# A change to a kernel

A Trainium2 kernel in raw Bass. Each change is traced through the code before it is run; then its result is given, and at the end why.

## The inputs

From the reference program:

~~~python
D_MODEL = 1024
BATCH = 1
SEQ = 256
DEPTH = 1
DEC_BATCH = 8
DEC_SEQ = 4
PAST_LEN = 1024
PAGE_SIZE = 128
NSA_HEADS = 8
NSA_KV_HEADS = 2
NSA_GROUP = NSA_HEADS // NSA_KV_HEADS
NSA_DH = 64
CMP_BLOCK = 32
CMP_STRIDE = 16
CMP_HIDDEN = 128
SLC_BLOCK = 64
SLC_TOPK = 16
WINDOW = 512
Q_BLOCK = 128
HG_HEADS = 4
HG_DK = 128
HG_DV = 128
HG_CHUNK = 64
N_EXPERTS = 32
TOP_K = 4
D_EXPERT = D_MODEL
SWIGLU_LIMIT = 7.0
SWIGLU_ALPHA = 1.702
EPS = 1e-6
NEG_INF = -1e30
FORCE_SCORE = 1e4
Q_W = NSA_HEADS * NSA_DH
KV_W = NSA_KV_HEADS * NSA_DH
NSA_GATE_W = 3 * NSA_HEADS
HG_QK_W = HG_HEADS * HG_DK
HG_V_W = HG_HEADS * HG_DV
SPLIT_SIZES = (Q_W, KV_W, KV_W, KV_W, KV_W, KV_W, KV_W, NSA_GATE_W, HG_QK_W, HG_QK_W, HG_V_W, HG_V_W, D_MODEL, D_MODEL)
IN_W = sum(SPLIT_SIZES)
kernel_name = 'nsa_hgrn2_gated_moe_decode_step'
~~~

The reference program's inputs, by name, type and shape:

~~~text
x_prompt: float32 [1, 256, 1024]
x_sample: float32 [8, 4, 1024]
c_prompt: float32 [1, 1024]
c_sample: float32 [8, 1024]
cache_cmp: float32 [1, 80, 128, 2, 2, 64]
cache_sel: float32 [1, 80, 128, 2, 2, 64]
state_win: float32 [1, 8, 512, 2, 2, 64]
state_hgrn: float32 [1, 8, 4, 128, 128]
page_table: int32 [8, 8]
w_ada: float32 [1, 1024, 6144]
b_ada: float32 [1, 6144]
norm_mix_pre: float32 [1, 1024]
norm_mix_post: float32 [1, 1024]
norm_ffn_pre: float32 [1, 1024]
norm_ffn_post: float32 [1, 1024]
w_in: float32 [1, 1024, 5400]
cmp_pe: float32 [1, 2, 32, 64]
cmp_w1: float32 [1, 2, 2048, 128]
cmp_w2: float32 [1, 2, 128, 64]
hg_lb_logits: float32 [2, 512]
hg_norm: float32 [1, 128]
w_branch_a: float32 [1, 512, 1024]
w_branch_b: float32 [1, 512, 1024]
w_out: float32 [1, 1024, 1024]
w_router: float32 [1, 1024, 32]
b_router: float32 [1, 32]
w_up: float32 [1, 32, 1024, 2048]
b_up: float32 [1, 32, 2048]
w_down: float32 [1, 32, 1024, 1024]
b_down: float32 [1, 32, 1024]
~~~

## The kernel

This version passes the check below. Parts that the changes do not touch are left out, as marked.

~~~python
from contextlib import ExitStack
import numpy as np
import concourse.bass as bass
from concourse import mybir
F32 = mybir.dt.float32
I32 = mybir.dt.int32
U32 = mybir.dt.uint32
ALU = mybir.AluOpType
ACT = mybir.ActivationFunctionType
AX = mybir.AxisListType.X
P = 128
D = 1024
KD = D // P
TP, NB, TS = 256, 8, 4
NS = NB * TS
PAST, PAGE = 1024, 128
NPG = PAST // PAGE
G, R, DH, H = 2, 4, 64, 8
WIN = 512
NCMP = PAST // 16 - 1
NCMP_P = TP // 16 - 1
HH, DK = 4, 128
E, TOPK = 32, 4
# ... lines 24 to 33 left out
ROWS = (P, P, NS)
SLOT = 64
CMAX = E + (TOPK * (TP + NS) - E) // SLOT
NCHUNK = CMAX + 1
EMPTY = 8192.0
NRES = TOPK * (TP + NS)
# ... lines 40 to 120 left out
        before = [s for s in after_ if s in todo]
# ... lines 122 to 173 left out
        for n, (s, (engine, us, before)) in enumerate(todo.items()):
# ... lines 175 to 193 left out
def build(nc, A, O):
    with ExitStack() as ctx:
        arena_w = 53200
        arena = ctx.enter_context(nc.sbuf_tensor("arena", [P, arena_w], F32))
        banks = [ctx.enter_context(nc.psum_tensor(f"bank{i}", [P, 512], F32)) for i in range(8)]
        sems = {}
        def S(name):
            name = STEP_OF[name][0] if name in STEP_OF else name
            if name not in sems:
                sems[name] = ctx.enter_context(nc.semaphore(name))
            return sems[name]
        def after(eng, name):
            eng.wait_ge(S(name), STEP_OF[name][1])
# ... lines 207 to 212 left out
        def view(a, n, *shape):
            v = arena[:, a:a + n]
            if len(shape) == 2:
                v = v.rearrange("p (a b) -> p a b", b=shape[1])
            elif len(shape) == 3:
                v = v.rearrange("p (a b c) -> p a b c", b=shape[1], c=shape[2])
            elif len(shape) == 4:
                v = v.rearrange("p (a b c d) -> p a b c d", b=shape[1], c=shape[2], d=shape[3])
            return v
# ... lines 222 to 225 left out
        ident = C("ident")
# ... lines 227 to 236 left out
        tab = take(3 * E).bitcast(I32)
        rowu = take(12).bitcast(U32)
        empty = take(P)[:, 0:1]
# ... lines 240 to 250 left out
        ss = tiny(4)
# ... lines 252 to 268 left out
        sq2 = tiny(6).rearrange("p (a b) -> p a b", b=2)
        wst = tiny(1)
        wts = tiny(12).rearrange("p (a b) -> p a b", b=4)
# ... lines 272 to 324 left out
        results = slots[0:NRES].rearrange("r (v c) -> (r v) c", v=2)
# ... lines 326 to 331 left out
        def link(eng, key, ins):
            order[key] += 1
            ins.then_inc(S(f"own_{key}"), 1)
            eng.wait_ge(S(f"own_{key}"), order[key])
# ... lines 336 to 374 left out
        dks = [ftake(D, 8, P) for _ in range(2)]
        dqs = [ftake(P, 8, 16) for _ in range(2)]
# ... lines 377 to 409 left out
        scr_at = fr["at"]
# ... lines 411 to 421 left out
        gt, up, aT, yc, xr, sg = (view(low + 512 * i, 512) for i in range(6))
# ... lines 423 to 427 left out
        xcT = ftake(512, KD, SLOT)
        bias = ftake(512)
        oneslot = ftake(3 * SLOT, 3, SLOT)
        slot_of = ftake(3 * NCHUNK, 3, NCHUNK)
        wdiag = ftake(NS)
        dense = ftake(3 * E, 3, E)
        assert fr["at"] <= mod_rows_at + 4 * D
        routed = n_t + 3 * D
        assert ring_at - routed >= 2 * D and ring_at + 7 * 2 * D <= wo_at and CONSTS["chunk0"][0] + NCHUNK <= x_at - 2 * D
        places = [ring_at + 4 * D * i for i in range(8)] + [x_at - 2 * D, spare]
        ring = [view(a, 4 * D) for a in places]
        R_ = len(ring)
        end_at = ring_at + 2 * 4 * D
        assert not {n % R_ for n in range(PIECES - 6, PIECES)} & {2, 3, 4, 5}
# ... lines 442 to 456 stand in the diff
        cmp_rows = A["cache_cmp"][0].rearrange("n (p s) k g d -> (n p) (s k g d)", s=8)
        sel_rows = A["cache_sel"][0].rearrange("n (p s) k g d -> (n p) (s k g d)", s=8)
        def tokens_of(b, q, g):
# ... lines 460 to 466 left out
        def _(sp):
            sp.dma_start(ctab[:, 0:FIRST], A["const"][:, 0:FIRST]).then_inc(S("ld_const0"), 16)
            sp.dma_start(pt8[0:NPG], A["page_table"].rearrange("b n -> n b"), allow_slow_non_contiguous=True).then_inc(S("ld_pt8"), 16)
            sp.dma_start(c9[0:1], A["c_prompt"]).then_inc(S("ld_c"), 16)
            sp.dma_start(c9[1:1 + NB], A["c_sample"]).then_inc(S("ld_c"), 16)
            sp.dma_start(pe_rows[0:32].rearrange("s (v d) -> s v d", v=2), A["cmp_pe"][0].rearrange("v s d -> s v d")
                         ).then_inc(S("ld_pe"), 16)
            sp.dma_start(brow[0:16], A["b_ada"][0, 0:2 * D].rearrange("(n c) -> n c", c=P)).then_inc(S("ld_pe"), 16)
            sp.dma_start(brow[16:24], A["norm_mix_pre"][0].rearrange("(n c) -> n c", c=P)).then_inc(S("ld_pe"), 16)
            for v in range(2):
                sp.dma_start(w1[DH * v:DH * v + DH], A["cmp_w1"][0, v].rearrange("(s d) h -> d s h", d=DH)).then_inc(S("ld_w1"), 16)
            sp.dma_start(w2, A["cmp_w2"][0].rearrange("v h d -> h v d")).then_inc(S("ld_w1"), 16)
# ... lines 479 to 487 left out
            sp.dma_start(x[:, 0:2], A["x_prompt"][0].rearrange("(i p) d -> p i d", p=P)).then_inc(S("ld_x"), 16)
            sp.dma_start(x[0:NS, 2], A["x_sample"].rearrange("b t d -> (b t) d")).then_inc(S("ld_x"), 16)
# ... lines 490 to 492 left out
            sp.dma_start(ctab[:, FIRST:], A["const"][:, FIRST:]).then_inc(S("ld_const"), 16)
            for j in range(4):
                src = A["b_ada"][0].rearrange("(n j c) -> j n c", j=4, c=P)[j, 4:12]
                sp.dma_start(bada[32 * j:32 * j + 32], src.unsqueeze(0).broadcast_to([32, 8, P])).then_inc(S("ld_bada"), 16)
            for i in range(3, len(SLABS)):
# ... lines 498 to 505 left out
                if i in (9, 11, 13):
                    b = i - 9
                    sp.wait_ge(S("pre_ps"), 2)
                    sp.dma_start(arena[:, gates_at + 1024 * b:gates_at + 1024 * (b + 2)].rearrange("p (b c) -> p b c", b=2),
                                 A["state_win"][0, b:b + 2].rearrange("b (p s) k g d -> p b (s k g d)", s=4)).then_inc(S("ld_win"), 16)
            sp.wait_ge(S("mod_v"), 12)
            sp.dma_start(arena[:, kept:kept + 2 * 1024].rearrange("p (b c) -> p b c", b=2),
                         A["state_win"][0, 6:8].rearrange("b (p s) k g d -> p b (s k g d)", s=4)).then_inc(S("ld_win2"), 16)
# ... lines 514 to 525 left out
            sp.dma_start(wr, A["w_router"][0].rearrange("(k p) e -> p k e", p=P)).then_inc(S("ld_wr"), 16)
            sp.dma_start(br, A["b_router"][0:1].broadcast_to([P, E])).then_inc(S("ld_wr"), 16)
            after(sp, "mod_w")
            sp.dma_start(lb, A["hg_lb_logits"][0:1].broadcast_to([P, 512])).then_inc(S("ld_hg"), 16)
            sp.dma_start(oml, A["hg_lb_logits"][1:2].broadcast_to([P, 512])).then_inc(S("ld_hg"), 16)
            sp.wait_ge(S("pv_ps"), 3)
            sp.dma_start(hgn, A["hg_norm"][0:1].broadcast_to([P, P])).then_inc(S("ld_hgn"), 16)
# ... lines 533 to 537 left out
            for j in range(min(NGATE, len(INSIDE) + 2)):
                load_gate(j)
                if j == 5:
                    sp.dma_start(O[7][0, :, 0:WIN - TS].rearrange("b t k g d -> b (t k g d)"),
                                 A["state_win"][0, :, TS:WIN].rearrange("b t k g d -> b (t k g d)")).then_inc(S("st_out"), 16)
            sp.wait_ge(S("ohT_ps"), 2)
            sp.wait_ge(S("state"), 2)
            sp.dma_start(s0, A["state_hgrn"][0].rearrange("b h k v -> k (b h) v")).then_inc(S("ld_s0"), 16)
# ... lines 546 to 554 left out
            def load_branch(k):
# ... lines 556 to 559 left out
                else:
                    sp.dma_start(wbr[k], A["w_branch_b"][0, P * (k - 4):P * (k - 4) + P]).then_inc(S("ld_wa"), 16)
# ... lines 562 to 578 left out
            sp.dma_start(arena[:, wo_at:wo_at + 8 * D].rearrange("p (k n) -> p k n", n=D),
                         A["w_out"][0].rearrange("(k p) n -> p k n", p=P)).then_inc(S("ld_wo"), 16)
            w_up, w_down = A["w_up"][0], A["w_down"][0]
# ... lines 582 to 591 left out
            for n in range(R_):
                if n == 3:
                    sp.wait_ge(S("out_ps"), 5)
                    sp.wait_ge(S("h2"), 1)
                    for r in range(4):
                        sp.dma_start(bias[32 * r:32 * r + E], A["b_up"][0][:, 512 * r:512 * r + 512]).then_inc(S("ld_bias"), 16)
                if n == 5:
                    sp.wait_ge(S("y1"), 5)
                    sp.dma_start(xd[0:TP].rearrange("(i p) d -> p i d", p=P), x[:, 0:2]).then_inc(S("st_state"), 16)
                    sp.dma_start(xd[TP:TP + NS], x[0:NS, 2]).then_inc(S("st_state"), 16)
# ... lines 602 to 606 left out
            after(sp, "tab")
            for n in range(R_, PIECES):
                e, q = (n - R_) // 6, (n - R_) % 6
                if q == 0:
# ... lines 611 to 622 stand in the diff
            sp.dma_start(xl[:, 0:2], xd[0:TP].rearrange("(i p) d -> p i d", p=P)).then_inc(S("ld_x"), 16)
            sp.dma_start(xl[0:NS, 2], xd[TP:TP + NS]).then_inc(S("ld_x"), 16)
            for n in range(4):
                i, half = n // 2, slice(512 * (n % 2), 512 * (n % 2) + 512)
# ... lines 627 to 633 left out
        def _(pe):
# ... lines 635 to 639 left out
            for k in range(KD):
                last = nc.tensor.transpose(banks[7][:, 32 * k:32 * k + 32], sc32[0:32, P * k:P * k + P], ident[0:32, 0:32])
            last.then_inc(S("sct_ps"), 1)
            pe.wait_ge(S("ld_pe"), 48)
            nc.tensor.transpose(banks[4][:, 0:32], pe_rows[0:32], ident[0:32, 0:32])
            nc.tensor.transpose(banks[4][:, 64:88], brow[0:24], ident[0:24, 0:24]).then_inc(S("peT_ps"), 1)
            def rows_to_hT(i):
# ... lines 647 to 652 left out
                for k in range(KD):
                    last = nc.tensor.transpose(banks[6 + k // 4][:, (k % 4) * P:(k % 4) * P + ROWS[i]],
                                               h_rows[0:ROWS[i], P * k:P * k + P], ident[0:ROWS[i], 0:ROWS[i]])
# ... lines 656 to 929 left out
            for n in range(2):
                nc.tensor.transpose(to_ring("out", n)[:, 0:P], o_ev[:, n], ident).then_inc(S("tr_ps"), 1)
# ... lines 932 to 944 left out
            def probabilities_T(u, t):
# ... lines 946 to 949 left out
                for r in range(R):
                    last = nc.tensor.transpose(banks[2][0:n, P * r:P * r + P], sP[u % 2][:, r, P * t:P * t + n], ident)
                last.then_inc(S("ppT_ps"), 1)
            def values_of(u):
# ... lines 954 to 958 left out
                for t in range(tiles):
                    for g in range(G):
                        if branch:
                            o = OFF[("vs", "vw")[branch - 1]] + DH * g
                            val = z[:, t, o:o + DH]
                        else:
                            val = vcb[0:NCMP_P, NB, DH * g:DH * g + DH]
                        last = mm(banks[3][DH * g:DH * g + DH, 256 * rp:256 * rp + 256], val, pTp[u % 2][0:n, t, 2 * g:2 * g + 2],
                                  start=branch == 0 and rp == 0, stop=branch == 2 and rp == 1 and t == tiles - 1)
                last.then_inc(S("p_pv"), 1)
            def hgrn_inputs(i):
                r = ROWS[i]
# ... lines 971 to 978 left out
                for h in range(HH):
# ... lines 980 to 982 left out
                    nc.tensor.transpose(b1[:, o], zc(i, "hq", 512)[:, c], ident[0:r, 0:r])
                    last = nc.tensor.transpose(b2[:, o], zc(i, "hf", 512)[:, c], ident[0:r, 0:r])
                last.then_inc(S("hg_ps"), 1)
            def hgrn_attention(i, h):
                if h == 0:
                    pe.wait_ge(S("hg_cp"), i + 1)
                if h:
# ... lines 990 to 996 stand in the diff
                pe.wait_ge(S("att"), HH * i + h + 1)
                last = mm(banks[5][:, c], att, zc(i, "hi", 512)[:, c], start=True, stop=i == 0)
                if i:
                    last = mm(banks[5][:, c], qe[:, h], state[:, h], start=False, stop=True)
                last.then_inc(S("o_ps"), 1)
            def hgrn_keys_back(i):
                pe.wait_ge(S("kd"), i + 1)
                for h in range(HH):
                    last = nc.tensor.transpose(banks[6][:, P * h:P * h + P], dks[0][:, h], ident)
# ... lines 1006 to 1013 left out
            outs_before = [sum(place_of[("out", (i,))] < place_of[("gates", (j, 0))] for i in range(2)) for j in INSIDE] + [2] * len(LEFT)
            gates_before = [sum(place_of[("gates", (j, 0))] < place_of[("out", (i,))] for j in INSIDE) for i in range(2)] + [NGATE]
            def gate_block(j, half):
# ... lines 1017 to 1022 left out
                for k in range(4 * half, 4 * half + 4):
                    last = mm(banks[7][:, 0:TP + NS], gate_piece[j % 2][:, k], hT[:, k], start=k == 0, stop=k == KD - 1)
                if half:
                    last.then_inc(S("gate_ps"), 1)
            def hgrn_out(i, src):
                r = ROWS[i]
# ... lines 1029 to 1033 left out
                for h in range(HH):
                    last = nc.tensor.transpose(banks[7][:, P * h:P * h + r], src[0:r, h], ident[0:r, 0:r])
# ... lines 1036 to 1153 left out
            for k in range(KD):
                for j in range(4):
                    last = mm(banks[5][32 * j:32 * j + 32, 0:256], mT[:, k, TP:TP + NS], wo[k][:, 256 * j:256 * j + 256],
# ... lines 1157 to 1183 left out
            def dispatch(first=False):
                for n, i in enumerate(ORDER):
                    if first and n == 2:
                        pe.wait_ge(S("h2"), 3)
                    for s in range(2):
                        last = mm(banks[5][SLOT * s:SLOT * s + SLOT, :], oneslot[0:ROWS[i], i], h2r[0:ROWS[i], i, 512 * s:512 * s + 512],
                                  start=n == 0, stop=n == 2)
                last.then_inc(S("xr_ps"), 1)
            def chunk_T():
# ... lines 1193 to 1198 stand in the diff
            mm(banks[4][:, 3 * E:4 * E], nchT[0:E], C("stri", E)[:, 0:E], start=True, stop=True)
            mm(banks[4][:, 4 * E:5 * E], nchT[0:E], C("tri", E)[:, 0:E], start=True, stop=True).then_inc(S("base_ps"), 1)
            pe.wait_ge(S("xr"), 1)
            chunk_T()
            after(pe, "tab")
            pe.wait_ge(S("ld_bias"), 64)
            for e in range(E):
                before = pe.value_load(tab[0:1, E + e:E + e + 1], min_val=0, max_val=CMAX)
# ... lines 1207 to 1212 stand in the diff
                           bias[32 * r:32 * r + E, :], start=True, stop=False)
                    for q in range(8):
                        n = 6 * e + q // 2
                        if q % 2 == 0:
                            pe.wait_ge(S(f"ld_piece{n % R_}"), 16 * (n // R_) + 16)
                        for part in range(2):
                            for s in range(2):
                                at = 2 * D * (q % 2) + D * part + 512 * s
# ... lines 1221 to 1234 stand in the diff
                    for k in range(4):
                        last = nc.tensor.transpose(banks[(3, 6)[k // 2]][:, P * (k % 2):P * (k % 2) + P], up_fours[:, k], ident)
                        if k % 2:
# ... lines 1238 to 1240 left out
                    pe.wait_ge(S("yc"), c)
                    for q in range(8, 12):
# ... lines 1243 to 1247 left out
                        for v in range(2):
                            f = 2 * (q - 8) + v
                            lhs = aT[:, P * (f % 4) + SLOT * (f // 4):P * (f % 4) + SLOT * (f // 4) + SLOT]
                            for s in range(2):
                                at = 2 * D * (q % 2) + D * v + 512 * s
                                last = mm(banks[4][SLOT * s:SLOT * s + SLOT, :], lhs, ring[n % R_][:, at:at + 512],
                                          start=f == 0, stop=f == 7)
# ... lines 1255 to 1289 stand in the diff
            act.wait_ge(S("ld_c"), 32)
            after(act, "zeroed")
            fn(sc32[0:1 + NB], c9[0:1 + NB], ACT.Silu).then_inc(S("silu_c"), 1)
            def root_mean_square(i, seq):
                r = ROWS[i]
                act.wait_ge(S("ss"), seq + 1)
                fn(rt_[0:r, i:i + 1], ss[0:r, i:i + 1], ACT.Sqrt, bias=eps_t[0:r], scale=1.0 / D).then_inc(S("rms"), 1)
            def hT_out(i):
                act.wait_ge(S("hT_ps"), i + 1)
                for v in range(2):
                    last = nc.scalar.copy(hT[:, 4 * v:4 * v + 4, P * i:P * i + ROWS[i]],
                                          banks[6 + v][:].rearrange("p (k t) -> p k t", k=4)[:, :, 0:ROWS[i]])
                last.then_inc(S("hT"), 1)
            for b in range(NB):
                for q in (0, 2):
                    act.wait_ge(S("pair_ps"), 4 * b + q + 1)
                    nc.scalar.copy(tokens_of(b, q, 0), groups_of(banks[q], 0))
                    nc.scalar.copy(tokens_of(b, q, 1), groups_of(banks[q], 1)).then_inc(S(f"pair_out{q}"), 1)
# ... lines 1308 to 1318 left out
            nc.scalar.copy(kcT[:, 0:NB * NCMP], banks[7][:, 0:NB * NCMP]).then_inc(S("comp_a"), 1)
# ... lines 1320 to 1360 left out
            def keys_out(what, b, half):
# ... lines 1362 to 1365 left out
                nc.scalar.copy(kTb[b % 2][:, 512 * half:512 * half + 512], bank[:]).then_inc(S("tr"), 1)
# ... lines 1367 to 1379 left out
            nc.scalar.copy(kcT[:, NB * NCMP:NC_ALL], banks[4][:, 160:160 + NCMP_P]).then_inc(S("own_a"), 1)
# ... lines 1381 to 1398 left out
            for i in range(2):
# ... lines 1400 to 1402 left out
                nc.scalar.copy(kT[:, :, P * i:P * i + P], bank[:, 0:256].rearrange("p (n t) -> p n t", n=2)).then_inc(S("tr"), 1)
# ... lines 1404 to 1408 left out
            nc.scalar.copy(o_ev[:, 0], banks[0][:, 0:P]).then_inc(S("oS"), 1)
# ... lines 1410 to 1425 left out
            def probs_T_out(u, t):
# ... lines 1427 to 1430 left out
                nc.scalar.copy(pTp[u % 2][0:n, t], banks[2][0:n, :].rearrange("p (r t) -> p r t", r=R)).then_inc(S("ppT"), 1)
# ... lines 1432 to 1448 left out
            def hgrn_inputs_out(i):
# ... lines 1450 to 1456 left out
                nc.scalar.copy(hkT, banks[6][:].rearrange("p (h t) -> p h t", h=HH)).then_inc(S("hg_cp"), 1)
                act.wait_ge(S("hg_cp"), i + 1)
                fn(ebT, bT, ACT.Exp).then_inc(S("ebT"), 1)
            def hgrn_decays(i, h):
                act.wait_ge(S("hd"), HH * i + h + 1)
                fn(dks[h % 2], dks[h % 2], ACT.Exp)
                fn(dqs[h % 2], dqs[h % 2], ACT.Exp).then_inc(S("he"), 1)
            def hgrn_end_decays(i):
                act.wait_ge(S("kd_d"), i + 1)
                fn(dks[0][:, 0:4], dks[0][:, 0:4], ACT.Exp).then_inc(S("kd_e"), 1)
            def hgrn_keys_out(i):
                act.wait_ge(S("kh_ps"), i + 1)
                nc.scalar.copy(kh, banks[6][:]).then_inc(S("kh"), 1)
            def hgrn_result_out(i):
# ... lines 1471 to 1473 left out
                nc.scalar.copy(oh, banks[5][:].rearrange("p (h v) -> p h v", h=HH)).then_inc(S("oh_cp"), 1)
            def gates_out(j):
                act.wait_ge(S("gate_ps"), j + 1)
                fn(gates[:, j], banks[7][:, 0:TP + NS], ACT.Tanh, scale=0.5).then_inc(S("gate_out"), 1)
# ... lines 1478 to 1509 left out
            def root(i, seq):
                r = ROWS[i]
                act.wait_ge(S("ss"), seq + 1)
                fn(rt_[0:r, i:i + 1], ss[0:r, i:i + 1], ACT.Sqrt, bias=eps_t[0:r], scale=1.0 / D).then_inc(S("rms"), 1)
# ... lines 1514 to 1524 left out
            def part_out(i):
                act.wait_ge(S("part_ps"), i + 1)
                nc.scalar.copy(partT[i], banks[(7, 5)[i]][:, 0:P]).then_inc(S("part"), 1)
# ... lines 1528 to 1540 left out
            root(0, 4)
            x_squares(0)
            root(0, 5)
            out_squares(1, 0)
            act.wait_ge(S("h2T_ps"), 1)
            nc.scalar.copy(hT2, banks[0][:, 0:KD * NS].rearrange("p (k t) -> p k t", t=NS)).then_inc(S("h2T"), 1)
            for half in range(2):
                act.wait_ge(S("h2T_ps"), 2 + half)
                nc.scalar.copy(xT0[:, 4 * half:4 * half + 4], banks[6 + half][:].rearrange("p (k t) -> p k t", t=P)).then_inc(S("h2T"), 1)
            part_out(0)
            out_squares(1, 1)
            root(1, 6)
            x_squares(1)
            root(1, 7)
            part_out(1)
            act.wait_ge(S("xr_ps"), 1)
            nc.scalar.copy(xr, banks[5][:]).then_inc(S("xr"), 1)
            by_half = banks[2][:].rearrange("p (k s t) -> p k s t", s=2, t=SLOT)
            xcT_half = xcT.rearrange("p (s k) t -> p k s t", s=2)
            act.wait_ge(S("xcT_ps"), 1)
            nc.scalar.copy(xcT_half, by_half).then_inc(S("xcT"), 1)
            after(act, "tab")
            for i in ORDER:
                r = ROWS[i]
                last = fn(wts[0:r, i], top8[0:r, i, 0:4], ACT.Exp, bias=negtop[0:r, i:i + 1], accum_out=wsum[0:r, i:i + 1])
            last.then_inc(S("wexp"), 1)
            last_chunk = act.value_load(tab[0:1, 3 * E - 1:3 * E], min_val=E - 1, max_val=CMAX - 1)
            def chunk_step(c):
# ... lines 1569 to 1571 left out
                nc.scalar.copy(xr, banks[5][:]).then_inc(S("xr"), 1)
                act.wait_ge(S("xcT_ps"), c + 2)
                nc.scalar.copy(xcT_half, by_half).then_inc(S("xcT"), 1)
                act.wait_ge(S("piece_used"), c * 12 + 12)
            with act.Fori(0, last_chunk) as c:
                chunk_step(c)
# ... lines 1578 to 1587 stand in the diff
                link(act, "act", fn(scr_end, accr[:, i], ACT.Square, accum_out=ss[:, i:i + 1]))
                fn(rt_[:, i:i + 1], ss[:, i:i + 1], ACT.Sqrt, bias=eps_t, scale=1.0 / D).then_inc(S("rms"), 1)
            after(act, "comb_ps")
            for half in range(2):
# ... lines 1592 to 1598 stand in the diff
            V.memset(sc32[0:32], 0.0).then_inc(S("zeroed"), 1)
            V.memset(ones, 1.0)
            V.memset(eps_t, EPS)
            V.memset(sq2, 0.0)
            V.memset(rowf, 0.0)
            V.memset(empty[0:SLOT], EMPTY)
            V.memset(empty[SLOT:P], EMPTY + 1)
# ... lines 1606 to 1616 left out
            def row_squares(i):
                r = ROWS[i]
                link(dve, "dve", V.tensor_tensor_reduce(h_rows[0:r], x[0:r, i], x[0:r, i], 1.0, 0.0, ALU.mult, ALU.add,
                                                        ss[0:r, i:i + 1]))
                V.tensor_copy(ss[0:r, 3:4], ss[0:r, i:i + 1]).then_inc(S("ss"), 1)
            def normed_rows(i):
                r = ROWS[i]
# ... lines 1624 to 1824 left out
            def probabilities(u):
# ... lines 1826 to 1835 left out
                V.tensor_tensor(sP[u % 2][:, :, 0:width], sP[u % 2][:, :, 0:width],
                                pr_coef[:, four].unsqueeze(2).broadcast_to([P, R, width]), ALU.mult).then_inc(S("p_probs"), 1)
# ... lines 1838 to 1924 left out
            V.tensor_tensor(vm, vh.unsqueeze(1).broadcast_to([P, NB, DK]),
                            C("bmask").unsqueeze(2).broadcast_to([P, NB, DK]), ALU.mult).then_inc(S("vm"), 1)
            dve.wait_ge(S("att_ps"), 2 * HH + 1)
            V.tensor_tensor(att_s[0:NS], banks[4][0:NS, 0:P].rearrange("p (h t) -> p h t", h=HH),
                            C("bt32", NS).unsqueeze(1).broadcast_to([NS, HH, NS]), ALU.mult).then_inc(S("att"), 1)
# ... lines 1930 to 1954 left out
            def summed(i, n):
                r = ROWS[i]
                dve.wait_ge(S("sq2"), n)
                V.tensor_tensor(ss[0:r, i:i + 1], sq2[0:r, i, 0:1], sq2[0:r, i, 1:2], ALU.add).then_inc(S("ss"), 1)
# ... lines 1959 to 1998 left out
            V.tensor_tensor(wrs, wr, modc[:, 0].unsqueeze(2).broadcast_to([P, KD, E]), ALU.mult).then_inc(S("ccol"), 1)
# ... lines 2000 to 2038 left out
            V.tensor_tensor(oneslot, C("slot1").unsqueeze(1).broadcast_to([P, 3, SLOT]),
                            slot0.unsqueeze(2).broadcast_to([P, 3, SLOT]), ALU.is_equal).then_inc(S("oneslot"), 1)
# ... lines 2041 to 2043 left out
            link(dve, "dve", V.tensor_scalar(roww[0:E, 0:JMAX - 1], C("iota")[0:E, 1:JMAX], float(SLOT), cntf[0:E, 0:1], ALU.mult, ALU.is_lt))
            link(dve, "dve", V.tensor_reduce(cntf[0:E, 1:2], roww[0:E, 0:JMAX - 1], AX, ALU.add))
            V.tensor_scalar(nchT[0:E], cntf[0:E, 1:2].broadcast_to([E, P]), 1.0, None, ALU.add).then_inc(S("nch"), 1)
            for i in range(3):
                V.tensor_scalar(negtop[0:ROWS[i], i:i + 1], top8[0:ROWS[i], i, 0:1], -1.0, None, ALU.mult)
            after(dve, "base_ps")
            V.tensor_copy(tab[0:1, 0:E], banks[4][0:1, 4 * E:5 * E])
            V.tensor_scalar(tab[0:1, 2 * E:3 * E], banks[4][0:1, 4 * E:5 * E], -1.0, None, ALU.add)
            V.tensor_copy(tab[0:1, E:2 * E], banks[4][0:1, 3 * E:4 * E]).then_inc(S("tab"), 1)
            link(dve, "dve", V.tensor_scalar(slotb, banks[4][:, 3 * E:4 * E], float(SLOT), None, ALU.mult))
            V.tensor_tensor(rank[:, 0:2], banks[4][:, 0:2 * E].rearrange("p (i e) -> p i e", e=E),
                            slotb.unsqueeze(1).broadcast_to([P, 2, E]), ALU.add)
            link(dve, "dve", V.tensor_tensor(rank[0:NS, 2], banks[4][0:NS, 2 * E:3 * E], slotb[0:NS], ALU.add))
            V.tensor_tensor(onr[:, 0:2], oneh[:, 0:2], rank[:, 0:2].unsqueeze(2).broadcast_to([P, 2, 4, E]), ALU.mult)
            link(dve, "dve", V.tensor_tensor(onr[0:NS, 2], oneh[0:NS, 2], rank[0:NS, 2].unsqueeze(1).broadcast_to([NS, 4, E]), ALU.mult))
# ... lines 2059 to 2061 left out
            link(dve, "dve", V.tensor_tensor(in_chunk[0], rowf.unsqueeze(2).broadcast_to([P, 12, NCHUNK]),
                                             C("chunk0").unsqueeze(1).broadcast_to([P, 12, NCHUNK]), ALU.subtract))
            link(dve, "dve", V.scalar_tensor_tensor(in_chunk[1], in_chunk[0], SLOT + 0.5, in_chunk[0], ALU.is_lt, ALU.mult))
            link(dve, "dve", V.tensor_scalar(in_chunk[1], in_chunk[1], 0.0, None, ALU.max))
            link(dve, "dve", V.tensor_reduce(slot_of, in_chunk[1].rearrange("p (i k) c -> p i c k", k=4), AX, ALU.add))
            V.tensor_tensor(onr[:, 0:2], oneh[:, 0:2], C("dest")[:, 0:8].rearrange("p (i k) -> p i k", i=2).unsqueeze(3).broadcast_to([P, 2, 4, E]),
                            ALU.mult)
            link(dve, "dve", V.tensor_tensor(onr[0:NS, 2], oneh[0:NS, 2], C("dest")[0:NS, 8:12].unsqueeze(2).broadcast_to([NS, 4, E]), ALU.mult))
            V.tensor_reduce(val[:, 0:2], onr[:, 0:2].rearrange("p i k e -> p i e k"), AX, ALU.add)
            V.tensor_reduce(val[0:NS, 2], onr[0:NS, 2].rearrange("p k e -> p e k"), AX, ALU.add).then_inc(S("val"), 1)
            dve.wait_ge(S("wexp"), 1)
            for i in range(3):
                r = ROWS[i]
                link(dve, "dve", V.reciprocal(wrec[0:r, i:i + 1], wsum[0:r, i:i + 1]))
                link(dve, "dve", V.tensor_scalar(wts[0:r, i], wts[0:r, i], wrec[0:r, i:i + 1], None, ALU.mult))
            V.tensor_tensor(oneh[:, 0:2], oneh[:, 0:2], wts[:, 0:2].unsqueeze(3).broadcast_to([P, 2, 4, E]), ALU.mult)
            link(dve, "dve", V.tensor_tensor(oneh[0:NS, 2], oneh[0:NS, 2], wts[0:NS, 2].unsqueeze(2).broadcast_to([NS, 4, E]), ALU.mult))
            V.tensor_reduce(dense[:, 0:2], oneh[:, 0:2].rearrange("p i k e -> p i e k"), AX, ALU.add)
            V.tensor_reduce(dense[0:NS, 2], oneh[0:NS, 2].rearrange("p k e -> p e k"), AX, ALU.add)
            for k in range(4):
# ... lines 2082 to 2091 stand in the diff
            after(dve, "tab")
            last_chunk = dve.value_load(tab[0:1, 3 * E - 1:3 * E], min_val=E - 1, max_val=CMAX - 1)
            def slots_read(c):
                dve.wait_ge(S("st_yc"), c * 32)
                dve.wait_ge(S("slot_ps"), c + 1)
                V.tensor_scalar(rowu[:, 0:1], banks[7][:, 0:1], empty, None, ALU.add)
            def chunk_step(c):
                dve.wait_ge(S("piece_used"), c * 12 + 8)
# ... lines 2100 to 2107 left out
                for v in range(2):
                    dve.wait_ge(S("aT_ps"), c * 2 + (v + 1))
                    V.tensor_copy(aT[:, 256 * v:256 * v + 256], banks[(3, 6)[v]][:, 0:256]).then_inc(S("aT"), 1)
            with dve.Fori(0, last_chunk) as c:
# ... lines 2112 to 2119 stand in the diff
                            dense[0:NS, 2, E - 1:E].unsqueeze(2).broadcast_to([NS, 2, SLOT]), ALU.mult).then_inc(S("ow"), 1)
            after(dve, "ow")
            one_slot(bass.ds(last_chunk + 1, 1))
# ... lines 2123 to 2130 stand in the diff
                    at = slice(512 * v, 512 * v + 512)
                    last = V.tensor_tensor(accr[:, i, at], banks[2 * i + v][:], accr[:, i, at], ALU.add)
                last.then_inc(S("acc"), 1)
                if i == 0:
                    dve.wait_ge(S("ld_gate"), 64)
                dve.wait_ge(S("acc"), i + 1)
                V.tensor_tensor(gath[:, 4 * i + 2], accr[:, i], gate_last[:, 0], ALU.mult)
            def added(i, seq):
                root_taken(i, seq)
                for v in range(2):
                    at = slice(512 * v, 512 * v + 512)
                    V.scalar_tensor_tensor(xl[:, i, at], gath[:, 4 * i + 2, at], rstd[:, i:i + 1], xl[:, i, at], ALU.mult, ALU.add
                                           ).then_inc(S("y2"), 1)
            completed(0)
            completed(1)
# ... lines 2146 to 2152 stand in the diff
            after(pool, "idx")
            for b in range(NB):
                pool.indirect_dma_start(
                    out=raw[b].rearrange("p s c -> p (s c)"), out_offset=None, in_=cmp_rows,
                    in_offset=bass.IndirectOffsetOnAxis(ap=idxu[:, b:b + 1], axis=0)).then_inc(S(landed[b]), 16)
            def gather_selected(b):
                pool.indirect_dma_start(
                    out=sel_raw[b].rearrange("p s c -> p (s c)"), out_offset=None, in_=sel_rows,
                    in_offset=bass.IndirectOffsetOnAxis(ap=idxu[:, b:b + 1], axis=0)
# ... lines 2162 to 2171 left out
                    pool.dma_start(at[1:1 + NS].rearrange("(b t) n c -> t b n c", t=TS)[t], mod[32 * j + 1:32 * j + 1 + NB]
                                   ).then_inc(S("st_mod"), 16)
            pool.wait_ge(S("pv_ps"), 2)
# ... lines 2175 to 2186 stand in the diff
        "w_down", "b_down"]
_OUTS = [(1, TP, D), (NB, TS, D), (1, 1, TP, 2, G, DH), (1, NB, TS, 2, G, DH), (1, 1, TP, 2, G, DH), (1, NB, TS, 2, G, DH),
         (1, 1, TP, 2, G, DH), (1, NB, WIN, 2, G, DH), (1, 1, HH, DK, DK), (1, NB, HH, DK, DK)]
def kernel(**inputs):
# ... lines 2191 to 2204 left out
    return tuple(r.results[0][f"out_{i}"] for i in range(len(_OUTS)))
~~~

## The check

Each version is built for the chip and then run in the instruction-level simulator with its race detector on. The run must end, and the outputs must be finite and agree with the reference within bounds. A version can fail by a data race, a semaphore race, a deadlock, NaN or inf, wrong values, a read of memory that it has not written, or a refusal by the build. The simulator fills memory that was never written with NaN and refuses most reads of bytes that still belong to an earlier tile.

## Change 1, to the kernel above

~~~diff
--- before.py
+++ after.py
@@ -442,15 +442,16 @@
         gath = view(end_at, 9 * D, 9, D)
         xl = view(end_at + 9 * D, 3 * D, 3, D)
         gate_last = view(end_at + 12 * D, 2 * D, 2, D)
-        bdown = view(end_at + 14 * D, D)
+        bdown = view(end_at + 14 * D, 512)
         onr = view(scr_at, 3 * 4 * E, 3, 4, E)
         val_at = CONSTS["chunk0"][0] + NCHUNK
         val = view(val_at, 3 * E, 3, E)
         assert val_at + 3 * E <= x_at - 2 * D
-        diag = view(scr_at, 4 * P, 4, P)
+        dense4 = view(scr_at, 3 * P, 3, 4, E)
         ow = view(scr_at + 4 * P, 3 * 2 * SLOT, 3, 2, SLOT)
         owT = view(routed, 3 * P)
         wT = view(routed + 3 * P, 3 * P)
+        zeros = view(routed, 512)
         assert routed + 6 * P <= scr_at and scr_at + 4 * P + 6 * SLOT <= ring_at
         scr_end = view(low, D)
         accr = view(n_t, 2 * D, 2, D)
@@ -611,12 +612,15 @@
                     until = sp.value_load(tab[0:1, 2 * E + e:2 * E + e + 1], min_val=0, max_val=CMAX - 1)
                 sp.wait_ge(S("piece_used"), until * 12 + 2 * (q + 1))
                 load_piece(n)
-            n_chunks = sp.value_load(tab[0:1, E - 1:E], min_val=E, max_val=CMAX)
-            sp.wait_ge(S("st_yc"), n_chunks * 32)
+            until = sp.value_load(tab[0:1, 3 * E - 2:3 * E - 1], min_val=0, max_val=CMAX - 1)
+            last_chunk = sp.value_load(tab[0:1, 3 * E - 1:3 * E], min_val=E - 1, max_val=CMAX - 1)
+            sp.wait_ge(S("piece_used"), until * 12 + 12)
+            for q in range(4):
+                sp.dma_start(bdown[32 * q:32 * q + E], A["b_down"][0][:, 512 * (q % 2):512 * (q % 2) + 512]).then_inc(S("ld_bdown"), 16)
+            sp.wait_ge(S("st_yc"), last_chunk * 32 + 16)
             by_token = slots[0:NRES].rearrange("(t k) d -> t k d", k=TOPK)
             for i in range(2):
                 sp.dma_start(gath[:, 4 * i:4 * i + 4], by_token[P * i:P * i + P]).then_inc(S(f"ld_gath{i}"), 16)
-            sp.dma_start(bdown[0:E], A["b_down"][0]).then_inc(S("ld_bias"), 16)
             for k in range(TOPK):
                 sp.dma_start(gath[NS * k:NS * k + NS, 8], by_token[TP:TP + NS, k]).then_inc(S("ld_gath2"), 16)
             broadcast_rows(gate_last, 3 * D, "ld_gate")
@@ -990,7 +994,8 @@
                     pe.wait_ge(S("att"), HH * i + h)
                 pe.wait_ge(S("hk_d"), HH * i + h + 1)
                 for s in range(8):
-                    last = mm(banks[4][:, 16 * s:16 * s + 16], dks[h % 2][:, s], dqs[h % 2][:, s], start=True, stop=True)
+                    keys = 64 if s < 4 else 16 * s + 16
+                    last = mm(banks[4][0:keys, 16 * s:16 * s + 16], dks[h % 2][:, s, 0:keys], dqs[h % 2][:, s], start=True, stop=True)
                 last.then_inc(S("att_ps"), 1)
             def hgrn_values(i, h):
                 c = slice(DK * h, DK * h + DK)
@@ -1193,6 +1198,12 @@
                 for k in range(4):
                     last = nc.tensor.transpose(banks[2][:, P * k:P * k + P], xr_pairs[:, k // 2, k % 2], ident)
                 last.then_inc(S("xcT_ps"), 1)
+            def slot_rows(e):
+                for i in range(3):
+                    for s in range(2):
+                        last = mm(banks[7][SLOT * s:SLOT * s + SLOT, 0:1], oneslot[0:ROWS[i], i], val[0:ROWS[i], i, e:e + 1],
+                                  start=i == 0, stop=i == 2)
+                last.then_inc(S("slot_ps"), 1)
             pe.wait_ge(S("oneslot"), 1)
             dispatch(True)
             after(pe, "nch")
@@ -1207,6 +1218,8 @@
                 upto = pe.value_load(tab[0:1, e:e + 1], min_val=1, max_val=CMAX)
                 with pe.Fori(before, upto) as c:
                     pe.wait_ge(S("xcT"), c + 1)
+                    if e > 0:
+                        slot_rows(e)
                     for r in range(4):
                         mm(banks[r // 2][SLOT * (r % 2):SLOT * (r % 2) + SLOT, :],
                            ident[32 * r:32 * r + E, 32 * r + e:32 * r + e + 1].broadcast_to([E, SLOT]),
@@ -1221,14 +1234,9 @@
                                 last = mm(banks[part][SLOT * s:SLOT * s + SLOT, :], xcT[:, q], ring[n % R_][:, at:at + 512],
                                           start=False, stop=q == 7)
                         last.then_inc(S("piece_used"), 1)
-                        if q == 4:
-                            if e == 0:
-                                after(pe, "val")
-                            for i in range(3):
-                                for s in range(2):
-                                    last = mm(banks[7][SLOT * s:SLOT * s + SLOT, 0:1], oneslot[0:ROWS[i], i], val[0:ROWS[i], i, e:e + 1],
-                                              start=i == 0, stop=i == 2)
-                            last.then_inc(S("slot_ps"), 1)
+                        if q == 4 and e == 0:
+                            after(pe, "val")
+                            slot_rows(e)
                     pe.wait_ge(S("oneslot"), c + 2)
                     dispatch()
                     pe.wait_ge(S("act"), c + 1)
@@ -1255,35 +1263,34 @@
                         last.then_inc(S("piece_used"), 1)
             after(pe, "ow")
             for i in range(3):
-                nc.tensor.transpose(banks[5][0:E, P * i:P * i + ROWS[i]], dense[0:ROWS[i], i], ident[0:ROWS[i], 0:ROWS[i]])
+                last = nc.tensor.transpose(banks[5][:, P * i:P * i + ROWS[i]], dense4[0:ROWS[i], i].rearrange("p q e -> p (q e)"),
+                                           ident[0:ROWS[i], 0:ROWS[i]])
             for i in range(3):
                 last = nc.tensor.transpose(banks[7][:, P * i:P * i + ROWS[i]], ow[0:ROWS[i], i].rearrange("p s t -> p (s t)"),
                                            ident[0:ROWS[i], 0:ROWS[i]])
             last.then_inc(S("wT_ps"), 1)
             summed_in = ((0, 1), (2, 3), (6, 7))
-            def rest_of_sum(i):
+            def biases(i):
+                for v in range(2):
+                    q = 32 * (2 * (i % 2) + v)
+                    mm(banks[summed_in[i][v]][0:ROWS[i], :], wT[q:q + E, P * i:P * i + ROWS[i]], bdown[q:q + E], start=True, stop=False)
+            def chunk_part(i):
                 r = ROWS[i]
                 for v in range(2):
-                    mm(banks[summed_in[i][v]][0:r, :], wT[0:E, P * i:P * i + r], bdown[0:E, 512 * v:512 * v + 512],
-                       start=False, stop=False)
-                for v in range(2):
                     last = mm(banks[summed_in[i][v]][0:r, :], owT[SLOT * v:SLOT * v + SLOT, P * i:P * i + r], yc[SLOT * v:SLOT * v + SLOT],
-                              start=False, stop=True)
+                              start=False, stop=i < 2)
                 return last
+            after(pe, "wT")
+            pe.wait_ge(S("ld_bdown"), 64)
+            for i in range(3):
+                biases(i)
             for i in range(2):
-                pe.wait_ge(S(f"ld_gath{i}"), 16)
-                for k in range(2):
-                    for v in range(2):
-                        mm(banks[summed_in[i][v]][:], diag[:, 2 * i + k], gath[:, 4 * i + k, 512 * v:512 * v + 512],
-                           start=k == 0, stop=False)
-                if i == 0:
-                    after(pe, "wT")
-                    pe.wait_ge(S("ld_bias"), 80)
-                rest_of_sum(i).then_inc(S(f"sum{i}"), 1)
+                chunk_part(i).then_inc(S(f"sum{i}"), 1)
+            chunk_part(2)
             pe.wait_ge(S("ld_gath2"), 64)
             for v in range(2):
-                mm(banks[6 + v][0:NS, :], wdiag, gath[:, 8, 512 * v:512 * v + 512], start=True, stop=False)
-            rest_of_sum(2).then_inc(S("comb_ps"), 1)
+                last = mm(banks[6 + v][0:NS, :], wdiag, gath[:, 8, 512 * v:512 * v + 512], start=False, stop=True)
+            last.then_inc(S("comb_ps"), 1)
         @block.scalar
         def _(act):
             fn = nc.scalar.activation
@@ -1578,10 +1585,10 @@
                 act.wait_ge(S("st_yc"), c * 32)
                 nc.scalar.copy(yc, banks[4][:]).then_inc(S("yc"), 1)
             chunk_step(last_chunk)
-            act.wait_ge(S("st_yc"), last_chunk * 32 + 32)
+            act.wait_ge(S("st_yc"), last_chunk * 32 + 16)
             nc.scalar.copy(yc, banks[4][:]).then_inc(S("last_yc"), 1)
             after(act, "wT_ps")
-            nc.scalar.copy(wT[0:E, 0:TP + NS], banks[5][0:E, 0:TP + NS])
+            nc.scalar.copy(wT[:, 0:TP + NS], banks[5][:, 0:TP + NS])
             nc.scalar.copy(owT[:, 0:TP + NS], banks[7][:, 0:TP + NS]).then_inc(S("wT"), 1)
             for i in range(2):
                 act.wait_ge(S("acc"), i + 1)
@@ -1592,7 +1599,7 @@
                 last = fn(scr_end[0:NS, 512 * half:512 * half + 512], banks[6 + half][0:NS, :], ACT.Square,
                           accum_out=sq2[0:NS, 2, half:half + 1])
             last.then_inc(S("sq2"), 1)
-            root(2, 8)
+            root(2, 6)
         @block.vector
         def _(dve):
             V = nc.vector
@@ -2082,10 +2089,9 @@
                 last = V.tensor_copy(wst[NS * k:NS * k + NS], wts[0:NS, 2, k:k + 1])
             link(dve, "dve", last)
             V.tensor_scalar(wdiag, C("stack32"), wst, None, ALU.mult).then_inc(S("wdiag"), 1)
-            for i in range(2):
-                for k in range(2):
-                    last = V.tensor_scalar(diag[:, 2 * i + k], ident, wts[:, i, k:k + 1], None, ALU.mult)
-            last.then_inc(S("diag"), 1)
+            for i in range(3):
+                last = V.tensor_copy(dense4[0:ROWS[i], i], dense[0:ROWS[i], i].unsqueeze(1).broadcast_to([ROWS[i], 4, E]))
+            V.memset(zeros, 0.0).then_inc(S("diag"), 1)
             def one_slot(c):
                 V.tensor_tensor(oneslot, C("slot1").unsqueeze(1).broadcast_to([P, 3, SLOT]),
                                 slot_of[:, :, c].broadcast_to([P, 3, SLOT]), ALU.is_equal).then_inc(S("oneslot"), 1)
@@ -2112,8 +2118,8 @@
                 slots_read(c)
                 one_slot(bass.ds(c + 1, 1))
                 chunk_step(c)
-            slots_read(last_chunk)
-            V.memset(yc, 0.0).then_inc(S("yc"), 1)
+            dve.wait_ge(S("slot_ps"), last_chunk + 1)
+            V.tensor_scalar(rowu[:, 1:2], banks[7][:, 0:1], empty, None, ALU.add).then_inc(S("zero_row"), 1)
             V.tensor_tensor(ow[:, 0:2], oneslot[:, 0:2].unsqueeze(2).broadcast_to([P, 2, 2, SLOT]),
                             dense[:, 0:2, E - 1:E].unsqueeze(3).broadcast_to([P, 2, 2, SLOT]), ALU.mult)
             V.tensor_tensor(ow[0:NS, 2], oneslot[0:NS, 2].unsqueeze(1).broadcast_to([NS, 2, SLOT]),
@@ -2123,8 +2129,9 @@
             chunk_step(last_chunk)
             for i in range(2):
                 dve.wait_ge(S(f"ld_gath{i}"), 16)
-                link(dve, "dve", V.tensor_scalar(accr[:, i], gath[:, 4 * i + 2], wts[:, i, 2:3], None, ALU.mult))
-                link(dve, "dve", V.scalar_tensor_tensor(accr[:, i], gath[:, 4 * i + 3], wts[:, i, 3:4], accr[:, i], ALU.mult, ALU.add))
+                link(dve, "dve", V.tensor_scalar(accr[:, i], gath[:, 4 * i], wts[:, i, 0:1], None, ALU.mult))
+                for k in range(1, TOPK):
+                    link(dve, "dve", V.scalar_tensor_tensor(accr[:, i], gath[:, 4 * i + k], wts[:, i, k:k + 1], accr[:, i], ALU.mult, ALU.add))
             def completed(i):
                 after(dve, f"sum{i}")
                 for v in range(2):
@@ -2146,7 +2153,7 @@
             dve.wait_ge(S("ld_x"), 64)
             added(0, 9)
             added(1, 10)
-            summed(2, 6)
+            summed(2, 4)
             residual(2, 11, [(512 * v, banks[6 + v][0:NS, :]) for v in range(2)], scr2, "y2", xl, gate_last)
         @block.gpsimd
         def _(pool):
@@ -2175,12 +2182,16 @@
             for b in range(6, NB):
                 gather_selected(b)
             after(pool, "tab")
-            n_chunks = pool.value_load(tab[0:1, E - 1:E], min_val=E, max_val=CMAX)
-            with pool.Fori(0, n_chunks) as c:
+            last_chunk = pool.value_load(tab[0:1, 3 * E - 1:3 * E], min_val=E - 1, max_val=CMAX - 1)
+            with pool.Fori(0, last_chunk) as c:
                 pool.wait_ge(S("yc"), c + 1)
                 pool.dma_start(slots[bass.ds(NRES + c, 1), 0:1], eps_t[0:1]).then_inc(S("st_yc"), 16)
                 pool.indirect_dma_start(out=results, out_offset=bass.IndirectOffsetOnAxis(ap=rowu[:, 0:1], axis=0), in_=yc, in_offset=None,
                                         bounds_check=2 * NRES - 1, oob_is_err=False).then_inc(S("st_yc"), 16)
+            after(pool, "diag")
+            pool.wait_ge(S("zero_row"), 1)
+            pool.indirect_dma_start(out=results, out_offset=bass.IndirectOffsetOnAxis(ap=rowu[:, 1:2], axis=0), in_=zeros, in_offset=None,
+                                    bounds_check=2 * NRES - 1, oob_is_err=False).then_inc(S("st_yc"), 16)
 _INS = ["x_prompt", "x_sample", "c_prompt", "c_sample", "cache_cmp", "cache_sel", "state_win", "state_hgrn", "page_table",
         "w_ada", "b_ada", "norm_mix_pre", "norm_mix_post", "norm_ffn_pre", "norm_ffn_post", "w_in", "cmp_pe", "cmp_w1",
         "cmp_w2", "hg_lb_logits", "hg_norm", "w_branch_a", "w_branch_b", "w_out", "w_router", "b_router", "w_up", "b_up",
~~~

### Trace

1. The hunks, in diff order.
   - Views: `bdown` shrinks to 512 columns; `diag` becomes `dense4` (384 columns at `scr_at`); `zeros` appears at `routed`, 512 columns, over `owT` and part of `wT`.
   - SP: waits on `piece_used` and `st_yc` change; four `bdown` loads use the new `ld_bdown`.
   - `hgrn_attention`: outputs in `banks[4]` cover only `keys` partitions.
   - PE loop: `slot_rows(e)` into `banks[7]` moves to the chunk's start for e > 0.
   - PE end: `dense4` transposes into `banks[5]`; biases open the sums; identity sums of `gath` go away.
   - ScalarE: `st_yc` count, a full-height `wT` copy, `root(2, 8)` becomes `root(2, 6)`.
   - VectorE: `dense4`, `zeros`, `rowu[:, 1:2]`, `zero_row`, a four-term `accr`, `summed(2, 6)` becomes `summed(2, 4)`.
   - Pool: loop to `last_chunk`, then one scatter of `zeros`.

2. Is the `bdown` space free when it is loaded? `end_at = ring_at + 2 * 4 * D` is place 2, and `end_at + 14 * D` is inside place 5. The last expert's pieces are 186..191, places 6, 7, 8, 9, 0, 1 with ten places. Places 2..5 last hold pieces of expert 30. `piece_used >= until * 12 + 12`, with `until` the last chunk of expert 30, covers their reads. Four loads of 16 give the 64 that PE waits for. Group q holds half q % 2.

3. `st_yc` by hand. Chunks 0..last_chunk-1 add 32 each and the zero scatter adds 16, so the total is last_chunk * 32 + 16. SP and ScalarE wait for exactly that total, so no subset satisfies them. A loop wait `c * 32` is met before chunk c's scatter is issued, because that scatter needs `yc` c + 1, which ScalarE gives after the wait.

4. `zeros` against `owT`/`wT`: ScalarE writes those after its wait for the full `st_yc`, so the scatter has finished reading. Other early views over `routed` are in left-out lines. The scatter waits for `diag` and `zero_row`; its offset column 1 is apart from column 0. The scatter is no longer held behind completion of chunk last_chunk-1's scatter, since `slots_read(last_chunk)` and its `st_yc` wait are gone. The Trainium skill's DMA page says two DMAs through one engine are not ordered. The rows named are those of different slots, so the bytes are distinct; whether a checker sees it by row is not shown. This remains a small doubt.

5. `hgrn_attention`: s = 0..3 write 64 partitions, s = 4 writes 80, s = 7 writes 128. The rest of columns 0..127 keeps old data. The VectorE reader for i < 2 is left out; the i = 2 reader multiplies by a mask. Older finite data would be masked away, but the previous full writer of that bank is not printed. Open, small.

6. `slot_rows` early: at chunk c, PE has already passed `oneslot` c + 1. VectorE reads `banks[7]` for chunk c - 1 before it makes that `oneslot`, so the bank is free. `one_slot(c + 1)` comes after `slot_ps` c + 1, so the operand stays until it is read. Expert 0 keeps q == 4 after `val`. One increment per chunk: counts agree.

7. PE end. `dense4` is read after `ow`, later on VectorE than its copies. Its bytes were `onr`, already reduced by the same engine. All banks 0..3, 6, 7 are opened after `wT`, which ScalarE gives after its reads of banks 5 and 7. Biases start each bank, `chunk_part` continues it, and `wdiag` closes 6 and 7. Partition starts agree: q for both `wT` and `bdown`. Bank 1 is opened from rows 32..63 and continued from rows 64..127. In between, `biases(2)` uses rows 32..63 again and `chunk_part`'s first matmul uses rows 0..63, so the earlier write has drained off that row group. `sum0`, `sum1`, `comb_ps` keep their order.

8. `accr` now takes four terms, each linked. VectorE reaches it after `chunk_step(last_chunk)`, whose `aT_ps` wait follows the last dispatch on PE. `ld_gath` orders the loads. This closes.

9. Do `root(2, 6)` and `summed(2, 4)` match any changed increments? `root` holds `act.wait_ge(S("ss"), seq + 1)`. The old call waited for 9, the new one for 7. No hunk removes an increment of `ss`: `summed` still ends with `.then_inc(S("ss"), 1)`, and the `accr` squares never incremented it. ScalarE has already run `root(1, 7)`, which waits for `ss` >= 8. So the new wait for 7 is satisfied at once and holds nothing.

10. The same for `sq2`. `summed` holds `dve.wait_ge(S("sq2"), n)`. The old 6 had to include the final increment, the one after `accum_out=sq2[0:NS, 2, half:half + 1]`, or the passing version would have read early. No hunk removes a producer; `out_squares` calls are untouched. With n = 4 the earlier increments already meet it.

11. Could something else order them? VectorE before `summed(2, 4)` waits on `sum0`, `sum1`, `ld_gate`, `ld_x` and, through `added`, presumably on `rms` for tiles 0 and 1. On ScalarE those roots stand before `after(act, "comb_ps")` and the squares of banks 6 and 7. Nothing holds VectorE until those squares end. On the other side, ScalarE's `root(2, 6)` reads `ss[0:NS, 2:3]` while VectorE's `summed` writes it, again with no wait between. The Trainium skill's overview says engines are independent processors and meet only through semaphores.

12. Consequence: `sq2[0:NS, 2, :]` is written by ScalarE and read by VectorE unordered, and `ss[0:NS, 2]` is written by VectorE and read by ScalarE unordered. Values would come from the earlier norm of the sample rows, finite but wrong. The waits themselves are met by definite increments, so the semaphores are not the racing thing.

13. Weighing: the weakened counts of steps 9 to 12 are unordered on every schedule and lie on printed lines; steps 4 and 5 are only possible trouble. The race detector should report the accesses to `sq2` or `ss` before the outputs are compared. The forecast is a data race.

Verdict before the run: it fails with a data race (chance of passing: 6 in 100).

### Result

The version failed with a data race.

~~~text
RaceCondition: Single-core race (core 0)
READ(arena) without proper synchronization with prior op WRITE(arena) which is Activation instruction #443, but this READ is only synchronized with Activation instructions through #442.
Prior Instruction I-8426 : ACT Activation wait:S[pe_step]>=22 out=[dt.float32@arena_set+5023:[[53200, 32], [1, 512]], dt.float32@arena_set+14781:[[53200, 32], [1, 1]]] in=[dt.float32@bank6_set:[[512, 32], [1, 512]], 0, 1, 0] func=ActivationFunctionType.Square 
Current Instruction I-9474 : DVE TensorTensor wait:S[sq2]>=4 out=[dt.float32@arena_set+14418:[[53200, 32], [1, 1]]] in=[dt.float32@arena_set+14781:[[53200, 32], [1, 1]], dt.float32@arena_set+14782:[[53200, 32], [1, 1]]] op=AluOpType.add  update:S[ss]++1
~~~

## Trying a fix

Steps 9 to 12 found this fault. VectorE's I-9474 waits for `sq2` >= 4, so it reads 14781 unordered with ScalarE's #443, I-8426. The repair restores 6 in `summed` and, for its `ss` twin, 8 in `root`, because no printed producer was removed.

~~~diff
--- before.py
+++ after.py
@@ -1600,5 +1600,5 @@
                           accum_out=sq2[0:NS, 2, half:half + 1])
             last.then_inc(S("sq2"), 1)
-            root(2, 6)
+            root(2, 8)
         @block.vector
         def _(dve):
@@ -2154,5 +2154,5 @@
             added(0, 9)
             added(1, 10)
-            summed(2, 4)
+            summed(2, 6)
             residual(2, 11, [(512 * v, banks[6 + v][0:NS, :]) for v in range(2)], scr2, "y2", xl, gate_last)
         @block.gpsimd
~~~

With 6, VectorE's sum waits for the final squares of banks 6 and 7; with 8, ScalarE's root waits for that sum's increment of `ss`. The chain runs one way, so no deadlock is expected if all producers remain. The remaining risks are wrong values from the partial writes of `banks[4]` or an unordered zero scatter; the reported race lies after both in the kernel, which makes them less likely. Chance of passing: 82 in 100.

The patched version passed the check.

The run confirms that the two restored counts together suffice for this check; the patched version was not run on a chip. The patch cures the fault: each wait now includes its last producer, and the rest of the change stays. The place of the reported race made only an earlier race less likely, not wrong values from `banks[4]`, since outputs are compared only after a run that ends; the pass is what speaks against those. The message named `sq2` alone, so the `root(2, 8)` edit, which no run tested by itself, rests on the code.

## Why change 1 failed

A wait for at least a count orders its reader only behind the increments that the count must include. That follows from the kernel's `wait_ge` and from the Trainium skill's overview, by which engines run in parallel and meet only through semaphores. Before the change, `summed(2, 6)` and `root(2, 8)` protected these lines by including the last producer.

A chip would be harmed too (not run): VectorE could add stale sums, and ScalarE could take the root of a stale `ss`.

The trace in hindsight. The forecast of a data race was right. Steps 9 to 11 decided it, and their counts hold: 9 against 7 for `ss`, 6 against 4 for `sq2`. Steps 10 and 11 rest partly on left-out bodies (`out_squares`, `root_taken`), as does step 12's earlier norm of the sample rows, and "presumably on `rms`" is a guess. Step 7 discusses only bank 1, and its claim that the earlier write has drained does not follow merely from later matmuls on those rows; banks 2 and 7 also change row groups, and a simulator pass settles none of that for a chip. The doubts of steps 4 and 5 stay in the patched version, whose pass clears them for this check only. The `ss` pair of steps 9 and 11 was never reported by a run; `root(2, 8)` closes it by the code.

To carry over. When a change lowers a semaphore count that a consumer waits for, recount the increments that can arrive before the producer that the consumer needs, less any that the change removes; if they alone meet the new count, something else, such as another wait or an explicit drain, must order the two.
